# A change to a kernel

A Trainium2 kernel in raw Bass. Each change is traced through the code before it is run; then its result is given, and at the end why.

## The inputs

From the reference program:

~~~python
D_MODEL = 1024
BATCH = 1
SEQ = 256
DEPTH = 2
PLE_DIM = 256
DIFF_HEADS = 8
DIFF_HEAD_DIM = 64
DIFF_V_DIM = 2 * DIFF_HEAD_DIM
MLA_HEADS = 8
MLA_Q_RANK = 384
MLA_KV_RANK = 256
MLA_NOPE_DIM = 64
MLA_ROPE_DIM = 32
MLA_V_DIM = 64
ROPE_THETA = 10000.0
REL_BUCKETS = 32
REL_MAX_DIST = 128
DENSE_FF = 2816
N_EXPERTS = 8
TOP_K = 2
EXPERT_FF = 3584
EXPERT_BLOCK = 128
Q_BLOCK = 128
EPS = 1e-5
DEEPNORM_ALPHA = (2.0 * DEPTH) ** 0.25
DEEPNORM_BETA = (8.0 * DEPTH) ** -0.25
N_DENSE = (DEPTH + 1) // 2
N_MOE = DEPTH // 2
DIFF_Q_COLS = DIFF_HEADS * 2 * DIFF_HEAD_DIM
DIFF_K_COLS = DIFF_HEADS * 2 * DIFF_HEAD_DIM
DIFF_V_COLS = DIFF_HEADS * DIFF_V_DIM
GATE_COLS = 2 * D_MODEL
IN_SIZES = (DIFF_Q_COLS, DIFF_K_COLS, DIFF_V_COLS, MLA_Q_RANK, MLA_KV_RANK, MLA_ROPE_DIM, GATE_COLS)
IN_SPLIT_IDX = [sum(IN_SIZES[:j + 1]) for j in range(len(IN_SIZES) - 1)]
IN_COLS = sum(IN_SIZES)
GRID_W = 64
EPS_2 = 1e-6
A_HEADS = 8
A_KV_HEADS = 2
A_HEAD_DIM = 64
A_BLOCK = 128
def setup_inputs(seed=0):
    out = dict(first_inputs(seed))
    for name, value in second_inputs(seed + 1).items():
        if name != "x":
            out[name + "_2"] = value
    return out
def setup_inputs(seed=0):
    import zlib
    import numpy as np
    out = dict(_drawn_inputs(seed))
    spreads = {}
    factors = {'b_gate': 4.847,
     'diff_subln_g': 3.43,
     'mla_q_norm_g': 4.995,
     'mla_kv_norm_g': 7.088,
     'q_norm_g_2': 8.0,
     'k_norm_g_2': 8.0}
    for name, (base, spread) in spreads.items():
        noise = np.random.default_rng([zlib.crc32(name.encode()), seed]).standard_normal(out[name].shape)
        drawn = base * np.exp(spread * noise) if base else spread * noise
        out[name] = jnp.asarray(drawn.astype(out[name].dtype))
    for name, factor in factors.items():
        out[name] = (out[name] * factor).astype(out[name].dtype)
    return out
~~~

## The kernel

This version passes the check below. Parts that the changes do not touch are left out, as marked.

~~~python
import math
from contextlib import ExitStack
from dataclasses import dataclass
import concourse.bass as bass
from concourse import mybir
from concourse.alu_op_type import AluOpType as ALU
F32 = mybir.dt.float32
F32R = mybir.dt.float32r
I32 = mybir.dt.int32
I16 = mybir.dt.int16
ACT = mybir.ActivationFunctionType
AX = mybir.AxisListType
# ... lines 13 to 19 left out
ALL = slice(None)
PARTS = ((0, 0, 256), (1, 256, 128))
ROUNDS = [(k_, i_) for k_ in range(2) for i_ in range(3)]
JOINT = {("wo", 0, 1): "m0", ("wo", 1, 1): "m1", ("wo2", 0, 1): "f20", ("wo2", 1, 1): "f21", ("dn", 0, 1): "n1",
# ... lines 24 to 27 left out
THIRD = 344
# ... lines 29 to 42 left out
class Counts:
    def __init__(self, new):
        self.new, self.sems, self.n, self.known, self.found = new, {}, {}, None, {}
    def up(self, name, *keys, by=1):
        if name not in self.sems:
            self.sems[name] = self.new(name)
        self.n[name] = self.n.get(name, 0) + by
# ... lines 50 to 58 left out
class Memory:
    def __init__(self, nc, ctx):
# ... lines 61 to 64 left out
        self.ps = [ctx.enter_context(nc.psum_tensor(f"ps{i}", [128, 1024], F32)) for i in range(4)]
# ... lines 66 to 69 left out
        self.xT = hl("xT", [128, 8, 256], ctx, "right")
        self.ident = t("ident", [128, 128])
# ... lines 72 to 209 left out
        self.S = [t(f"S{k}", [128, 2, 4, 64], F32, c) for k in range(2)]
# ... lines 211 to 217 left out
class Gemm:
    def __init__(self, stage, x, W, form, kt, n0, w, needs=()):
        self.stage, self.x, self.form, self.kt, self.n0, self.w, self.needs = stage, x, form, kt, n0, w, needs
        self.split = self.fresh = self.early = None
        if form == "b":
            self.units = [(W, 0, kt, n0 + c, min(256, w - c)) for c in range(0, w, 256)]
        elif form == "m":
            self.units = [(W, k, 2, n0, w) for k in range(0, kt, 2)]
        else:
            self.units = [(W, k, min(4, kt - k), n0, w) for k in range(0, kt, 4)]
class Plan:
# ... lines 229 to 236 left out
        self.units, self.unit, self.end, self.whole, self.before = [], {}, [], [], []
# ... lines 238 to 261 left out
    def mixer(self, i):
        a, m = self.a, self.m
        W = a["w_in"][i]
        xt = [("xT", f"{'xf'[i]}0", 1)]
        job = []
        for nm, n0 in (("q", 0), ("k", 1024)):
            for cb in range(2):
                job += self.gemm((nm, i, cb), "qkv", m.xT, W, "b", 8, n0 + 512 * cb, 512, xt)
        for cb in range(2):
            job += self.gemm(("v", i, cb), "qkv", m.xT, W, "a", 8, 2048 + 512 * cb, 512, xt)
        o = self.order
        far, bias = lambda *n: [("far", k) for k in n], lambda *n: [("bias", k) for k in n]
        cq = self.gemm(("cq", i), "mla", m.xT, W, "a", 8, 3072, 384, xt)
        ck = self.gemm(("ck", i), "mla", m.xT, W, "a", 8, 3456, 288, xt)
# ... lines 276 to 308 left out
        for cb in (2, 3, 0, 1):
            job += self.gemm(("g", i, cb), "gate", m.xT, W, "a", 8, 3744 + 512 * cb, 512, xt)
# ... lines 311 to 338 left out
    def ffn(self, i):
        a, m, o = self.a, self.m, self.order
        xt = [("xT", f"m{i}", 1)]
        pg, pp = [], []
        for cb in range(2):
            if i == 0:
                pg.append(self.gemm(("pg", i, cb), "ple", m.xT, a["w_ple_gate"][i], "a", 8, 512 * cb, 512, xt))
# ... lines 346 to 348 left out
        if i == 0:
            o += pg[0] + pg[1]
            for cb in range(6):
                for nm, W in (("w1", a["dense_w1"][0]), ("w3", a["dense_w3"][0])):
                    o += self.gemm((nm, cb), "ffn", m.xT, W, "b", 8, 512 * cb, min(512, 2816 - 512 * cb), xt)
# ... lines 354 to 356 left out
        else:
            W = a["w_route_gate"]
            pr = [self.gemm(("pr", c), "route", m.xT, W, "a", 8, THIRD * c, THIRD, xt) for c in range(3)]
# ... lines 360 to 384 left out
    def mixer2(self, l):
# ... lines 386 to 388 left out
        xt = [("xT", f"n{l}", 1)]
        din = []
        for j in range(3):
            din.append(self.gemm(("dc", l, j), "conv", m.xT, W, "b", 8, 768 + 512 * j, 512, xt))
        zb = [self.gemm(("zb", l, k), "conv", m.xT, W, "a", 8, 2304 + 272 * k, 272, xt) for k in range(2)]
        job = []
        for col in range(4):
            job += self.gemm(("gm", l, col), "gate", m.xT, W, "a", 8, 2848 + 512 * col, 512, xt)
        o += [("cstart", l)]
        o += self.gemm(("qa", l), "grid", m.xT, W, "a", 8, 0, 512, xt)
        self.gemms["qa", l].split = f"n{l}"
        o += self.gemm(("ka", l), "grid", m.xT, W, "a", 8, 512, 256, xt)
# ... lines 401 to 451 left out
    def ffn2(self, l):
        a, m, o = self.a, self.m, self.order
        o += [("rms", f"f2{l}"), ("fstart", l)]
        xt = [("xT", f"f2{l}", 1)]
        for cb in range(6):
            for k in range(2):
                o += self.gemm(("up", l, cb, k), "ffn2", m.xT, a["w_up_2"][l], "b", 8, 2816 * k + 512 * cb,
# ... lines 459 to 526 left out
class Tensor(Engine):
# ... lines 528 to 568 left out
    def do(self, step):
# ... lines 570 to 572 left out
        elif what == "embed":
            self.e.wait_ge(*self.at("ld", "ident"))
# ... lines 575 to 657 left out
        elif what == "odT":
            self.e.wait_ge(*self.at("odn", a[0]))
            ps, src = self.fill(("odT",) + a, ("odT",) + a), self.m.odn[:, :, :, :].rearrange("p y h n -> p y (h n)")
            for y in range(2):
                for k in range(4):
                    ins = self.e.transpose(ps[:, y * 512 + k * 128:y * 512 + k * 128 + 128], src[:, y, k * 128:k * 128 + 128],
                                           self.m.ident[:, :])
# ... lines 665 to 672 left out
    def joint(self, g):
# ... lines 674 to 676 left out
        ps, (xh, xl) = self.psum(*g), G.x
        for t in range(2):
            c = slice(t * 128, t * 128 + 128)
            for j in (n - 2, n - 1):
                u = self.p.unit[g, j]
                _, k0, kc, n0, w = self.p.units[u]
# ... lines 683 to 694 left out
    def unit(self, g, j):
# ... lines 696 to 703 left out
        _, k0, kc, n0, w = self.p.units[u]
# ... lines 705 to 708 left out
        ps = self.psum(*g)
        early = j == 0 and G.early
        if early:
            self.e.wait_ge(*self.at("hiT", *G.needs[0]))
        elif len(G.needs) == len(G.units):
            self.e.wait_ge(*self.at(*G.needs[j]))
        elif G.split:
            pass
        elif j == 0 and not G.fresh:
            for need in G.needs:
                self.e.wait_ge(*self.at(*need))
        self.e.wait_ge(*self.at("lo", u))
        v = lambda t: t[:, 0:kc * w].rearrange("p (c n) -> p c n", c=kc)
        wh, wl = v(self.m.hi[u % NHL]), v(self.m.lo[u % NHL])
        if G.form == "b":
            for c in range(w // 128):
                o = (n0 - G.n0) // 128 + c
                s = slice(c * 128, c * 128 + 128)
                if j == 0 and c == 0 and G.fresh:
                    out = ps[:, o * 256:o * 256 + 256]
                    for h in range(2):
                        self.e.wait_ge(*self.at("hiT", "xT", G.fresh, 1, h))
                        for k in range(4 * h, 4 * h + 4):
                            self.e.matmul(out, wh[:, k, s], xh[:, k, :], start=(k == 0), stop=False)
                            self.e.matmul(out, wl[:, k, s], xh[:, k, :], start=False, stop=False)
                    self.e.wait_ge(*self.at("xT", G.fresh, 1))
                    for k in range(8):
                        ins = self.e.matmul(out, wh[:, k, s], xl[:, k, :], start=False, stop=(k == 7))
                    continue
                for k in range(kt):
                    ins = self.mm3(ps[:, o * 256:o * 256 + 256], wh[:, k, s], wl[:, k, s], xh[:, k, :], xl[:, k, :],
                                   k == 0, k == kt - 1)
        else:
            tiles = range(2)
            if early:
                for t in range(2):
                    c = slice(t * 128, t * 128 + 128)
                    for k in range(4):
                        self.e.matmul(ps[:, t * 512:t * 512 + w], xh[:, k, c], wh[:, k, :], start=(k == 0), stop=False)
                        self.e.matmul(ps[:, t * 512:t * 512 + w], xh[:, k, c], wl[:, k, :], start=False, stop=False)
                self.e.wait_ge(*self.at(*G.needs[0]))
                for t in range(2):
                    c = slice(t * 128, t * 128 + 128)
                    for k in range(4):
                        ins = self.e.matmul(ps[:, t * 512:t * 512 + w], xl[:, k, c], wh[:, k, :], start=False, stop=False)
                tiles = ()
            for t in tiles:
                c = slice(t * 128, t * 128 + 128)
                if j == 0 and G.split:
                    if t == 1:
                        self.normed(G.split, 1)
                    self.e.wait_ge(*self.at("hiT", "xT", G.split, t, 0))
                    for k in range(4):
                        self.e.matmul(ps[:, t * 512:t * 512 + w], xh[:, k, c], wh[:, k, :], start=(k == 0), stop=False)
                        self.e.matmul(ps[:, t * 512:t * 512 + w], xh[:, k, c], wl[:, k, :], start=False, stop=False)
                    self.e.wait_ge(*self.at("xT", G.split, t, 0))
                    for k in range(4):
                        ins = self.e.matmul(ps[:, t * 512:t * 512 + w], xl[:, k, c], wh[:, k, :], start=False, stop=False)
                    continue
                if j == 1 and G.split:
                    self.e.wait_ge(*self.at("xT", G.split, t))
                for k in range(kc):
                    ins = self.mm3(ps[:, t * 512:t * 512 + w], xh[:, k0 + k, c], xl[:, k0 + k, c], wh[:, k, :],
                                   wl[:, k, :], k0 + k == 0, k0 + k == kt - 1)
                if last and t == 0 and g[0] in ("bd", "od"):
                    ins.then_inc(*self.up("mm_" + G.stage, ("full",) + g + (0,)))
        if last:
            ins.then_inc(*self.up("mm_" + G.stage, ("unit", u), ("full",) + g, ("full",) + g + (1,)))
            self.close(*g)
        else:
            ins.then_inc(*self.up("mm_" + G.stage, ("unit", u)))
    def turned(self, stage, src, key, k0, kc):
        ps = self.fill(key, key)
        for k in range(kc):
            for t in range(2):
                o = (k * 2 + t) * 128
                ins = self.e.transpose(ps[:, o:o + 128], src[:, t, (k0 + k) * 128:(k0 + k + 1) * 128],
                                       self.m.ident[:, :])
        ins.then_inc(*self.up("turned_" + stage, ("full",) + key))
    def normed(self, tag, t):
        if tag[0] == "n" or tag[0:2] == "f2":
            self.tile("ln", self.m.hrm, tag, t, ("rms", tag, t, 0), ("rms", tag, t, 1))
        elif tag != "f1":
# ... lines 792 to 807 stand in the diff
            for t in range(2):
                ins = self.e.transpose(ps[0:dk, (h * 2 + t) * 128:(h * 2 + t + 1) * 128], src[:, t, h0 + h, 0:dk],
                                       self.m.ident[:, :])
        ins.then_inc(*self.up("turned_" + stage, ("full",) + key))
    def distances(self, i):
        e, m, key = self.e, self.m, ("far", i)
        ps = self.fill(key, ("bias", i))
        self.open.add(self.p.slot[key])
        if i == 0:
            e.wait_ge(*self.at("nT"))
            e.wait_ge(*self.at("pick"))
        for j in range(4 if i < 8 else 8):
            k = 16 * i + 4 * j if i < 8 else 32 * (i - 8) + 4 * j
            own = m.pick[:, k:k + 4, :].rearrange("p g j -> p (g j)")
            if i < 8:
                ins = e.matmul(ps[:, 256 * j:256 * j + 256], own, m.nT[:, 0:256], start=True, stop=True)
            else:
                ins = e.matmul(ps[:, 128 * j:128 * j + 128], own, m.nT[:, 256:384], start=True, stop=True)
        ins.then_inc(*self.up("mm_table", ("full",) + key))
    def bias(self, i):
        e, m, ps = self.e, self.m, self.psum("far", i)
        g, dt = m.ge[i % 2], m.dt[:, :, :, :].rearrange("p a x h -> p (a x h)")
        e.wait_ge(*self.at("reach", i))
        if i == 0:
            e.wait_ge(*self.at("dt"))
        for j in range(4 if i < 8 else 8):
            if i < 8:
                for q in range(2):
                    o = 512 * (1 - q) + 64 * j
                    ins = e.matmul(ps[:, o:o + 64], g[:, 256 * j + 128 * q:256 * j + 128 * q + 128], dt, start=True, stop=True)
            else:
                ins = e.matmul(ps[:, 64 * j:64 * j + 64], g[:, 128 * j:128 * j + 128], dt, start=True, stop=True)
        ins.then_inc(*self.up("mm_table", ("full", "bias", i)))
        self.close("far", i)
    def mla_scores(self, i, hp):
        e, m = self.e, self.m
        if hp == 0:
            for nm in ("hTq", "hTk"):
                for h0 in (0, 4):
                    e.wait_ge(*self.at(nm, i, h0))
        ps = self.fill(("ms", i, hp), ("ms", i, hp))
        for q in range(2):
            h = 2 * hp + q
            for part, o, n in PARTS:
                qo = 128 - 128 * part
                ins = e.matmul(ps[:, q * 512 + o:q * 512 + o + n], m.qTm[:, h, qo:qo + 128], m.kTm[:, h, 0:n],
                               start=True, stop=True)
        ins.then_inc(*self.up("mm_mla", ("full", "ms", i, hp)))
    def turn_scores(self, stage, s, key, ready, b, nb):
        self.e.wait_ge(*self.at(*ready))
        ps = self.fill(key, key)
        for q in range(2):
            for k in range(nb):
                ins = self.e.transpose(ps[:, q * 512 + k * 128:q * 512 + k * 128 + 128],
                                       s[:, b, q, k * 128:k * 128 + 128], self.m.ident[:, :])
        ins.then_inc(*self.up("turned_" + stage, ("full",) + key))
    def mla_values(self, i, hp):
        e, m, b = self.e, self.m, hp % 2
        ps = self.fill(("mp", i, hp), ("ob", i, hp))
        e.wait_ge(*self.at("mt", i, hp))
        for q in range(2):
            h = 2 * hp + q
            o = lambda t: ps[:, q * 512 + t * 64:q * 512 + t * 64 + 64]
            e.matmul(o(1), m.pT[:, b, q, 0:128], m.vm[:, 0, h, :], start=True, stop=False)
            e.matmul(o(1), m.pT[:, b, q, 128:256], m.vm[:, 1, h, :], start=False, stop=True)
            ins = e.matmul(o(0), m.pT[:, b, q, 256:384], m.vm[:, 0, h, :], start=True, stop=True)
        ins.then_inc(*self.up("mm_mla", ("full", "mp", i, hp)))
    def diff_scores(self, i, h):
        e, m = self.e, self.m
        if h == 0:
            e.wait_ge(*self.at("ev", "q", i, 1))
            e.wait_ge(*self.at("ev", "k", i, 1))
        ps = self.fill(("ds", i, h), ("ds", i, h))
        for qo, o, n in ((128, 0, 256), (0, 256, 128)):
            for j in range(2):
                r = slice(64 * j, 64 * j + 64)
                ins = e.matmul(ps[:, j * 512 + o:j * 512 + o + n], m.qT[r, h, qo:qo + 128], m.kT[r, h, 0:n],
                               start=True, stop=True)
        ins.then_inc(*self.up("mm_diff", ("full", "ds", i, h)))
    def diff_turn(self, i, h):
        e, m, b = self.e, self.m, h % 2
        ps = self.fill(("dv", i, h), ("oa", i, h))
        self.open.add(self.p.slot["dv", i, h])
        e.wait_ge(*self.at("dw", i, h))
        for k in range(3):
            ins = e.transpose(ps[:, k * 128:k * 128 + 128], m.w[:, b, k * 128:k * 128 + 128], m.ident[:, :])
# ... lines 894 to 896 left out
        ps = self.psum("dv", i, h)
# ... lines 898 to 912 left out
        G, w, ps = self.p.gemms[g], self.weight(g, j), self.psum(*g)
# ... lines 914 to 973 left out
        ps = self.fill(("pos",), ("cnt",))
# ... lines 975 to 984 left out
        ps = self.fill(key, key)
# ... lines 986 to 992 left out
    def lift(self, ex):
        e, m = self.e, self.m
        ps = self.fill(("xe", ex), ("xe", ex, 0), ("xe", ex, 1))
        e.wait_ge(*self.at("xg", ex, 0))
        n = SLOTS if self.tiles == 1 else 128
        for c in range(2):
            for k in range(4 * c, 4 * c + 4):
                ins = e.transpose(ps[:, k * 128:k * 128 + n], m.xg[0:n, 0, k * 128:k * 128 + 128], m.ident[0:n, 0:n])
            ins.then_inc(*self.up("turned_moe", ("full", "xe", ex, c)))
    def upper(self, ex):
        e, m = self.e, self.m
        ps = self.fill(("xu", ex))
# ... lines 1005 to 1007 left out
        for k in range(8):
            ins = e.transpose(ps[:, k * 128:k * 128 + 128], m.xg[:, 1, k * 128:k * 128 + 128], m.ident[:, :])
        ins.then_inc(*self.c.up("mm_low", ("full", "xu", ex)))
        e.wait_ge(*self.at("xu", ex))
    def turn(self, ex):
        e, m = self.e, self.m
        ps = self.fill(("turn", ex), ("selgT", ex))
        e.wait_ge(*self.at("sel", ex))
        for s in range(2):
            for q in range(2):
                o = s * 256 + q * 128
                ins = e.transpose(ps[:, o:o + 128], m.selg[:, q, 96 + s * 128:224 + s * 128], m.ident[:, :])
        ins.then_inc(*self.up("turned_moe", ("full", "turn", ex)))
        ps = self.fill(("turn3", ex), ("selgT", ex))
        for i in range(3):
            for q in range(2):
                o = i * 256 + q * 128
                ins = e.transpose(ps[:, o:o + 128], m.selg[:, q, 32 * i:32 * i + 128], m.ident[:, :])
        ins.then_inc(*self.up("turned_moe", ("full", "turn3", ex)))
    def across(self, ex, cb):
        e, m = self.e, self.m
        ps = self.fill(("ac", ex, cb), ("hTd" if self.tiles == 1 else "hTe", ex, cb))
# ... lines 1030 to 1032 left out
        for k in range(4):
            for t in range(2):
                o = k * 256 + t * 128
                ins = e.transpose(ps[:, o:o + 128], m.hb[:, cb % 2, t, k * 128:k * 128 + 128], m.ident[:, :])
        ins.then_inc(*self.c.up("mm_low", ("full", "ac", ex, cb)))
    def scatter(self, q):
        e, m = self.e, self.m
        ps = self.fill(("sc", q), ("y", q))
        tok = slice(q * 128, q * 128 + 128)
        e.wait_ge(*self.at("combined", q))
        for c in range(2):
            e.matmul(ps[:, 512 * c:512 * c + 512], m.ident[:, :], m.y1[:, q, 512 * c:512 * c + 512], start=True, stop=False,
# ... lines 1045 to 1062 left out
    def conv_turn(self, l, j):
        e, m = self.e, self.m
        key = ("ctr", l, j)
        ps = self.fill(key, key)
        e.wait_ge(*self.at("cv", l, j))
        for q in range(2):
            for k in range(4):
                ins = e.transpose(ps[:, q * 512 + k * 128:q * 512 + k * 128 + 128], m.cv[j][:, k, q * 128:q * 128 + 128],
                                  m.ident[:, :])
        ins.then_inc(*self.up("turned_conv", ("full",) + key))
    def grid_turn(self, l):
        e, m = self.e, self.m
        ps = self.fill(("gTq", l), ("gTq", l))
        for r in range(4):
            for t in range(2):
                o = (r * 2 + t) * 128
                ins = e.transpose(ps[:, o:o + 128], m.qk[:, t, 2 * r:2 * r + 2, :].rearrange("p h n -> p (h n)"),
                                  m.ident[:, :])
        ins.then_inc(*self.up("turned_grid", ("full", "gTq", l)))
        ps = self.fill(("gTk", l), ("gTk", l))
        for g in range(2):
            for t in range(2):
                o = (g * 2 + t) * 128
                ins = e.transpose(ps[:, o:o + 128], m.kk2[:, t, g, :, :].rearrange("p a n -> p (a n)"), m.ident[:, :])
        ins.then_inc(*self.up("turned_grid", ("full", "gTk", l)))
    def grid_scores(self, l, hp):
# ... lines 1089 to 1091 left out
        ps = self.fill(("gs", l, hp), ("gexp", l, hp))
        for o, qo in ((0, 128), (256, 0)):
            for q in range(2):
                r = slice(64 * q, 64 * q + 64)
# ... lines 1096 to 1100 left out
        ps = self.fill(("gp", l, hp), ("ob2", l, hp))
# ... lines 1102 to 1117 left out
    def delta_front(self, what, l, t=0, d=0):
        e, m = self.e, self.m
        key = (what, l, t, d) if what in ("de", "qkT") else (what, l, t) if what != "dd" else (what, l)
        if what == "dd":
# ... lines 1122 to 1126 left out
            for c in range(2):
                r = slice(64 * c, 64 * c + 64)
# ... lines 1129 to 1132 left out
            for c in range(2):
                ins = e.matmul(v(ALL, 512 * c + 64), m.mk[64 * c:64 * c + 64, 2, 0:1].broadcast_to([64, 128]), g(c),
                               start=True, stop=True)
        elif what == "de":
            ps = self.fill(key, ("e0", l, t, d))
            e.wait_ge(*self.at("spread", l, t, d))
            for c in range(2):
                r = slice(64 * c, 64 * c + 64)
                ins = e.matmul(ps[r, 0:512], m.mk[r, 2, :], self.spread(t, d)[r, :], start=True, stop=True)
        elif what == "kq":
# ... lines 1143 to 1145 left out
            for j in range(2):
                for r_ in range(4):
                    ins = e.transpose(ps[:, j * 512 + r_ * 128:j * 512 + r_ * 128 + 128],
                                      m.qkv[:, 1 - j, t, r_ * 128:r_ * 128 + 128], m.ident[:, :])
        elif what == "gram":
# ... lines 1151 to 1153 left out
            for j in range(2):
                for r_ in range(4):
                    for c in range(2):
                        for a_ in range(2):
                            hp, s = slice(64 * a_, 64 * a_ + 64), slice(64 * c, 64 * c + 64)
# ... lines 1159 to 1165 left out
    def blocks_turned(self, ps, src):
        for h in range(8):
            for c in range(2):
                r, s = slice(64 * c, 64 * c + 64), slice(h * 64, h * 64 + 64)
                ins = self.e.matmul(ps[r, s], src[r, s], self.m.mk[r, 3, :], start=True, stop=True)
        return ins
    def turn_pairs(self, out, src):
        for r_ in range(4):
            ins = self.e.transpose(out(r_), src[:, 128 * r_:128 * r_ + 128], self.m.ident[:, :])
# ... lines 1175 to 1207 left out
    def delta_used(self, l, step):
        e, m = self.e, self.m
        ps = self.fill(("u", l, step), ("u", l, step, 1))
        for d in range(2):
            e.wait_ge(*self.at("W", 5, l, step, d))
            e.wait_ge(*self.at("R", l, step, d))
            for h in range(8):
                for c in range(2):
                    r, o = slice(64 * c, 64 * c + 64), 512 * (c ^ d) + h * 64
# ... lines 1217 to 1227 left out
    def delta_scan(self, what, l, step, n):
        e, m, N = self.e, self.m, (l, step, n)
        first, S = step == 0 and n == 0, m.S[n % 2]
        rows = [slice(64 * (n ^ d), 64 * (n ^ d) + 64) for d in range(2)]
        half = lambda h: slice(64 * (h % 2), 64 * (h % 2) + 64)
# ... lines 1233 to 1262 left out
        ps = self.fill(("s2",) + N, ("S",) + N)
# ... lines 1264 to 1285 left out
def half(k):
    return slice(64 * k, 64 * k + 64)
def span(o, n=64):
    return slice(o, o + n)
def bands(ps, n=2):
# ... lines 1291 to 1295 left out
ROWS = [(slice(0, 64), ALL, ALL), (slice(64, 128), 0, 1), (slice(64, 128), 1, 0)]
MIXED = [(0, ALL, slice(0, 4, 3)), (1, 0, 2), (1, 1, 1)]
# ... lines 1298 to 1301 left out
class Scalar(Engine):
# ... lines 1303 to 1322 left out
    def do(self, step):
# ... lines 1324 to 1331 left out
        elif what == "tables":
            e.activation(m.pick[:, :, :], m.ident[:, :].unsqueeze(2).broadcast_to([128, 128, 32]), ACT.Copy) \
# ... lines 1334 to 1375 left out
        elif what == "gates":
            c = slice(2 * a[1], 2 * a[1] + 2)
# ... lines 1378 to 1486 left out
    def product(self, g, G):
# ... lines 1488 to 1496 left out
        ps = self.psum(*g)
# ... lines 1498 to 1512 left out
        elif nm == "uq":
            e.activation(m.qr[:, :, G.n0:G.n0 + G.w], bands(ps)[:, :, 0:G.w], ACT.Copy) \
# ... lines 1515 to 1572 left out
        elif nm == "zb":
# ... lines 1574 to 1576 left out
            to, of = (slice(240, 512), slice(0, 272)) if k else (slice(0, 240), slice(32, 272))
# ... lines 1578 to 1658 left out
    def tile_high(self, tag, t, stage="ln"):
        ps = bands(self.psum("xT", tag, t), 8)
        for c in range(2):
            k = slice(4 * c, 4 * c + 4)
            self.high(stage, ("xT", tag, t, c), ps[:, k, :], self.m.xT[0][:, k, t * 128:t * 128 + 128])
    def rms(self, tag):
        l = int(tag[-1])
        g = ("dn", l - 1) if tag[0] == "n" else ("wo2", l)
        if tag == "n0":
# ... lines 1668 to 1683 left out
    def squares(self, t):
        for c in range(2):
            self.e.wait_ge(*self.at("ln", "f1", t, c))
            self.square("n0", t, c)
# ... lines 1688 to 1691 left out
    def delta(self, what, *a):
        e, m = self.e, self.m
        d = a[-1]
        if what == "dd":
# ... lines 1696 to 1699 left out
            for a_ in range(2):
                hp = slice(64 * a_, 64 * a_ + 64)
# ... lines 1702 to 1741 left out
class Vector(Engine):
# ... lines 1743 to 1764 left out
    def do(self, step):
# ... lines 1766 to 1786 left out
        elif what == "cT":
            for nm, n, dst in (("cqT", 3, m.cqT), ("ckT", 2, m.ckT)):
                key = (nm, a[0])
                self.low("mla", key, bands(self.psum(*key), 4)[:, 0:n, :], dst, (ALL, ALL, ALL))
        elif what == "rope":
            self.rope(a[0])
        elif what == "ms":
            b = a[1] % 2
            mb = m.cmask[:, :].unsqueeze(1).broadcast_to([128, 2, 384])
# ... lines 1796 to 1811 left out
        elif what == "obl":
            key = ("obT", a[0])
            self.low("diff", key, bands(self.psum(*key), 4), m.obT, (ALL, ALL, ALL))
# ... lines 1815 to 1820 left out
        elif what == "oaT":
            self.low("merge", ("oaT",) + a, bands(self.psum("oaT", *a), 4), m.oaT, (ALL, slice(a[1], a[1] + 4), ALL))
        elif what == "mT":
            self.low("merge", ("mT",) + a, bands(self.psum("mT", *a), 4), m.mT,
                     (ALL, slice(4 * a[1], 4 * a[1] + 4), ALL))
        elif what == "ln":
            self.layernorm(a[0])
        elif what == "pT":
            self.low("ple", ("pT",) + a, bands(self.psum("pT", *a), 4)[:, 0:2, :], m.pTe if a[0] == 0 else m.pTe1,
                     (ALL, ALL, ALL))
# ... lines 1831 to 1896 left out
        elif what == "obT2":
            self.low("grid", ("obT2",) + a, bands(self.psum("obT2", *a), 4), m.oaT2, (ALL, ALL, ALL))
# ... lines 1899 to 1906 left out
        elif what == "qkn":
# ... lines 1908 to 1910 left out
            for j in range(2):
                x3 = m.qkv[:, j].rearrange("p t (h n) -> p (t h) n", n=64)
                ins = e.tensor_tensor(x3, x3, m.rs[:, 16 * j:16 * j + 16].unsqueeze(2).broadcast_to([128, 16, 64]), ALU.mult)
# ... lines 1914 to 1926 left out
        elif what == "mdT":
            self.low("merge2", ("mdT",) + a, bands(self.psum("mdT", *a), 4), m.mT2,
                     (ALL, slice(4 * a[1], 4 * a[1] + 4), ALL))
# ... lines 1930 to 1938 left out
    def tables(self):
# ... lines 1940 to 1962 left out
        e.tensor_tensor(m.dtf[:, :, :], self.psum("step")[:, 0:8].unsqueeze(1).broadcast_to([128, 4, 8]),
                        m.own[:, 0:4].unsqueeze(2).broadcast_to([128, 4, 8]), ALU.mult).then_inc(*self.up("d_table"))
# ... lines 1965 to 1969 left out
    def put_bias(self, i):
        e, m, ps = self.e, self.m, self.psum("far", i)
        e.wait_ge(*self.at("full", "bias", i))
        if i < 8:
            k = slice(16 * i, 16 * i + 16)
            dst = m.bias[:, :, :].rearrange("p h (a n) -> p h a n", a=3)[:, :, 0:3:2, k]
            src = bands(ps)[:, :, 0:256].rearrange("p a (n x h) -> p x h a n", x=2, h=8)
            mask = m.cmask[:, :].rearrange("p (a n) -> p a n", a=3)[:, 0:3:2, k].unsqueeze(1).broadcast_to([128, 8, 2, 16])
        else:
            k = slice(128 + 32 * (i - 8), 160 + 32 * (i - 8))
            dst = m.bias[:, :, k]
            src = ps[:, 0:512].rearrange("p (n x h) -> p x h n", x=2, h=8)
            mask = m.cmask[:, k].unsqueeze(1).broadcast_to([128, 8, 32])
# ... lines 1983 to 2034 left out
    def rope(self, i):
# ... lines 2036 to 2040 left out
        for t in range(2):
            for src, nh in ((q4[:, t, :, 64:96], 8), (m.ck[:, t, 256:288].unsqueeze(1), 1)):
                cs = m.cos[:, t, :].unsqueeze(1).broadcast_to([128, nh, 16])
                sn = m.sin[:, t, :].unsqueeze(1).broadcast_to([128, nh, 16])
# ... lines 2045 to 2054 left out
            e.tensor_copy(m.kk[:, t, :, 64:96], m.ck[:, t, 256:288].unsqueeze(1).broadcast_to([128, 8, 32])) \
# ... lines 2056 to 2061 left out
    def heads_out(self, stage, full, sm, ob, key):
# ... lines 2063 to 2066 left out
        for q in range(2):
            po = bands(self.psum(*full))[:, :, (1 - q) * 64:(1 - q) * 64 + 64]
            oo = ob[:, 1 - q, 128 * hp:128 * hp + 128].rearrange("p (m n) -> p m n", m=2)
            rb = sm[:, b, q::2].unsqueeze(2).broadcast_to([128, 2, 64])
# ... lines 2071 to 2087 left out
    def diff_scores(self, i, h):
# ... lines 2089 to 2091 left out
        bb = m.bias[:, h, :].unsqueeze(1).broadcast_to([128, 2, 384])
# ... lines 2093 to 2111 left out
    def diff_norm(self, i):
# ... lines 2113 to 2122 left out
        e.tensor_tensor(o16, o16, r.unsqueeze(2).broadcast_to([128, 16, 128]), ALU.mult).then_inc(*self.up("d_diff"))
        e.wait_ge(*self.prev)
        e.wait_ge(*self.at("ld", "sg", i))
        e.tensor_tensor(o16, o16, m.sg[:, :].unsqueeze(1).broadcast_to([128, 16, 128]), ALU.mult) \
            .then_inc(*self.up("d_diff", ("dnorm", i)))
    def layernorm(self, tag):
# ... lines 2129 to 2135 left out
        for t in range(2):
# ... lines 2137 to 2157 left out
            if tag == "f1" and t:
                self.rms_tile("n0", 0)
# ... lines 2160 to 2162 left out
            for c in range(2):
                k = slice(512 * c, 512 * c + 512)
# ... lines 2165 to 2174 left out
        xx, ps = (m.y0 if g[0] == "w2" else m.x)[:, t, 512:1024], bands(self.psum(*g))[:, t, :]
# ... lines 2176 to 2181 left out
    def tile_low(self, tag, t, stage="ln"):
        ps = bands(self.psum("xT", tag, t), 8)
        for c in range(2):
            k = slice(4 * c, 4 * c + 4)
            self.low(stage, ("xT", tag, t, c), ps[:, k, :], self.m.xT, (ALL, k, slice(t * 128, t * 128 + 128)),
                     *([("xT", tag, t)] if c else []))
    def product(self, g, G):
# ... lines 2189 to 2193 left out
        ps = self.psum(*g)
# ... lines 2195 to 2211 left out
        cols = slice(512 * g[-1], 512 * g[-1] + 512)
# ... lines 2213 to 2245 left out
        elif nm == "w3":
# ... lines 2247 to 2252 left out
            self.low("ffn", ("hT", cb), m.tmp[:, 0:n].rearrange("p (k n) -> p k n", n=256), m.hT,
                     (ALL, slice(4 * cb, 4 * cb + G.w // 128), ALL))
# ... lines 2255 to 2284 left out
    def gated(self, c):
        e, m = self.e, self.m
        o, n0 = (8, 0) if c == 0 else (0, THIRD * c - 8)
        gE, cols = m.gE1[:, :, o:THIRD], slice(n0, n0 + THIRD - o)
# ... lines 2289 to 2299 left out
    def rank(self):
# ... lines 2301 to 2303 left out
        rb = m.rv[:, :].unsqueeze(1).broadcast_to([128, 2, 8])
        wide = lambda x_: x_.unsqueeze(2).broadcast_to([128, 2, 8])
        for s in range(2):
            e.tensor_reduce(m.mm[:, s, :], m.lgt[:, :, :], AX.X, ALU.max).then_inc(*self.up("d_route"))
            e.wait_ge(*self.prev)
            e.tensor_tensor(m.ky[:, :, :], m.lgt[:, :, :], wide(m.mm[:, s, :]), ALU.is_equal).then_inc(*self.up("d_route"))
# ... lines 2310 to 2314 left out
            e.tensor_tensor(m.oh[:, s, :, :], rb, wide(m.kx[:, :]), ALU.is_equal).then_inc(*self.up("d_route"))
# ... lines 2316 to 2327 left out
    def places(self):
        e, m = self.e, self.m
        rb = m.rv[:, :].unsqueeze(1).broadcast_to([128, 2, 8])
# ... lines 2331 to 2361 left out
    def route(self):
        e, m = self.e, self.m
        wide = lambda x_: x_.unsqueeze(2).broadcast_to([128, 2, 8])
        e.wait_ge(*self.at("g12s"))
        e.tensor_tensor(m.gz[:, :, :], m.g12[:, 1:3, :], m.off7[:, :, :], ALU.mult)
        for s in range(2):
            ins = e.tensor_tensor(m.oh[:, s, :, :], m.oh[:, s, :, :], wide(m.g12[:, 1 + s, :]), ALU.mult)
# ... lines 2369 to 2374 left out
        ps = self.psum("pos")
# ... lines 2376 to 2398 left out
    def rms(self, tag):
# ... lines 2400 to 2402 left out
        for t in range(2):
            if tag != "n0":
# ... lines 2405 to 2407 left out
            if tag != "n0" or t:
                self.rms_tile(tag, t)
        self.tile_low(tag, 1)
        if tag != "n0":
            self.more()
    def rms_tile(self, tag, t):
# ... lines 2414 to 2422 left out
        for c in range(2):
            k = slice(512 * c, 512 * c + 512)
            e.scalar_tensor_tensor(m.hrm[:, t, k], m.x[:, t, k], r, m.gn[:, k], ALU.mult, ALU.mult) \
                .then_inc(*self.up("d_ln", ("rms", tag, t, c), ("rms", tag, t)))
    def head_norm(self, sem, key, x3, n, g, sq, o, scale, post, done, first=()):
# ... lines 2428 to 2434 left out
        e.tensor_tensor(x3, x3, r.unsqueeze(2).broadcast_to([128, n, 64]), ALU.mult).then_inc(*self.up(sem, done))
        if g is not None:
            e.wait_ge(*self.prev)
            e.tensor_tensor(x3, x3, g.unsqueeze(1).broadcast_to([128, n, 64]), ALU.mult).then_inc(*self.up(sem, done))
# ... lines 2439 to 2466 left out
    def grid_rope(self, l, t):
# ... lines 2468 to 2471 left out
        tb = lambda k: m.gr[:, t, k, :].rearrange("p (a n) -> p a n", a=2).unsqueeze(1).broadcast_to([128, 10, 2, 16])
# ... lines 2473 to 2484 left out
        e.tensor_copy(m.kk2[:, t], m.qk[:, t, 8:10, :].unsqueeze(2).broadcast_to([128, 2, 2, 64])) \
            .then_inc(*self.up("d_grid", ("grope", l, t)))
    def beta(self, l, k):
        e, m = self.e, self.m
        dl = m.bd[:, :, 16:32]
        dtb = m.al[:, 1, :].unsqueeze(1).broadcast_to([128, 2, 16])
        alb = m.al[:, 0, :].unsqueeze(1).broadcast_to([128, 2, 16])
# ... lines 2492 to 2507 left out
    def delta(self, what, *a):
        e, m, K = self.e, self.m, a[-3:]
        l, d = a[0], a[-1]
        wide = lambda x_, n=64: x_.unsqueeze(2).broadcast_to([128, 8, n])
        heads = lambda x_: x_.rearrange("p (h n) -> p h n", h=8)
        mask = lambda k: m.mk[:, k, :].unsqueeze(1).broadcast_to([128, 8, 64])
        sm = lambda k, t, d_: m.dsm[:, k, t, 8 * d_:8 * d_ + 8]
        if what == "dd":
            ps = self.psum("dd", l)
            v = lambda r, o: ps[r, o:o + 32].rearrange("p (t n) -> p t n", t=2)
            chunks = [(slice(64 * c, 64 * c + 64), 512 * c) for c in range(2)]
# ... lines 2519 to 2528 left out
        elif what == "de":
# ... lines 2530 to 2533 left out
            e.tensor_tensor(heads(m.E[d]), heads(self.psum("de", *a)[:, 0:512]), wide(sm(0, t, d)), ALU.subtract) \
# ... lines 2535 to 2557 left out
        elif what == "dr":
# ... lines 2559 to 2561 left out
            e.tensor_tensor(m.R[d][:, :, 0:64], vh, wide(m.bd[:, t, 8 * d:8 * d + 8]), ALU.mult)
            e.tensor_tensor(m.R[d][:, :, 64:128], kh, wide(sm(3, t, d)), ALU.mult).then_inc(*self.up("d_delta", ("R",) + K))
        else:
            for d in range(2):
                t, K = a[1] ^ d, a + (d,)
                e.wait_ge(*self.at("full", "lu", 5, *K))
                e.tensor_tensor(heads(m.Q[d][:, :]), heads(m.qkv[:, 0, t, :]), wide(sm(1, t, d)), ALU.mult) \
                    .then_inc(*self.up("d_delta", ("qf",) + K))
    def delta_scan(self, what, l, step, n):
# ... lines 2571 to 2573 left out
        before = (l, step, 0) if n else (l, 0, 1)
        if what == "s1":
# ... lines 2576 to 2586 left out
            for d in range(2):
                g = m.gt[:, n ^ d, step ^ d, 4 * d:4 * d + 4].unsqueeze(2).broadcast_to([128, 4, 64])
# ... lines 2589 to 2591 left out
        ps = self.psum("s2", *N)
# ... lines 2593 to 2638 left out
    def hidden_low(self, l, cb):
        n = min(512, 2816 - 512 * cb) // 128
        self.low("ffn2", ("hT2", l, cb), self.m.co[cb % 2][1][:, 0:n, :], self.m.hT2, (ALL, slice(4 * cb, 4 * cb + n), ALL))
class Pool(Engine):
# ... lines 2643 to 2661 left out
    def rows(self, key, dst, src, n):
        self.load(key, dst, src.broadcast_to([128, n]))
# ... lines 2664 to 2673 left out
    def do(self, step):
# ... lines 2675 to 2748 left out
        elif what == "rms" and a[0] == "n0":
            e.wait_ge(*self.at("full", "e2", 7))
            self.rows(("gn", "n0"), m.gn[:, :], w["norm_mix_g_2"][0:1, :], 1024)
# ... lines 2752 to 2764 left out
        elif what == "cstart":
            l = a[0]
            e.wait_ge(*self.at("xT", f"n{l}", 1))
# ... lines 2768 to 2775 left out
        elif what == "dd":
# ... lines 2777 to 2781 left out
            for t in range(2):
                for d in range(2):
                    e.tensor_tensor(self.spread(t, d).rearrange("p (h n) -> p h n", h=8),
                                    m.bd[:, t, 16 + 8 * d:24 + 8 * d].unsqueeze(2).broadcast_to([128, 8, 64]),
                                    m.mk[:, 1 - d, :].unsqueeze(1).broadcast_to([128, 8, 64]), ALU.mult) \
# ... lines 2787 to 2791 left out
        elif what == "zn":
# ... lines 2793 to 2796 left out
            e.tensor_tensor(zs, zs, m.ng[:, :].unsqueeze(1).broadcast_to([128, 16, 64]), ALU.mult) \
# ... lines 2798 to 2805 left out
        elif what == "kd":
# ... lines 2807 to 2810 left out
            e.tensor_tensor(heads(m.kd[d][:, :]), heads(m.qkv[:, 1, t, :]),
                            m.dsm[:, 2, t, 8 * d:8 * d + 8].unsqueeze(2).broadcast_to([128, 8, 64]), ALU.mult) \
                .then_inc(*self.up("p_delta", ("kd",) + a))
        elif what == "fstart":
            l = a[0]
            e.wait_ge(*self.at("xT", f"f2{l}", 1))
# ... lines 2817 to 2824 left out
    def delta_decayed(self, l, t, d):
# ... lines 2826 to 2828 left out
        e.tensor_tensor(heads(m.A[t][d][:, :]), heads(m.A[t][d][:, :]),
                        m.bd[:, t, 8 * d:8 * d + 8].unsqueeze(2).broadcast_to([128, 8, 64]), ALU.mult) \
            .then_inc(*self.up("p_delta", ("Ab", l, t, d)))
    def delta_mask(self, k, l, step, d):
# ... lines 2833 to 2844 left out
        e.tensor_tensor(heads(m.E[d] if k else self.first_inverse(K)), heads(m.A[t][d][:, :]),
                        m.mk[:, 4 + 6 * d + k, :].unsqueeze(1).broadcast_to([128, 8, 64]), ALU.mult) \
            .then_inc(*self.up("p_delta", (("E", k) if k else ("M0",)) + K))
class Sync(Engine):
# ... lines 2849 to 2851 left out
    def run(self):
        e, m, p = self.e, self.m, self.p
        e.dma_start(m.ident[:, :], self.a["c_ident"]).then_inc(*self.c.up("ident", ("ld", "ident"), by=16))
# ... lines 2855 to 2875 left out
def program(nc, a, out):
    with ExitStack() as ctx:
# ... lines 2878 to 2880 left out
        a["units"] = nc.dram_tensor("in_units_dram", (size,), F32, kind="ExternalInput").ap()
# ... lines 2882 to 2904 left out
def laid_out(units):
    import numpy as np
    rows = [W[k0 * 128:(k0 + kc) * 128, n0:n0 + w].reshape(kc, 128, w).transpose(1, 0, 2).reshape(-1)
            for W, k0, kc, n0, w in units]
# ... lines 2909 to 2977 left out
~~~

## The check

Each version is built for the chip and then run in the instruction-level simulator with its race detector on. The run must end, and the outputs must be finite and agree with the reference within bounds. A version can fail by a data race, a semaphore race, a deadlock, NaN or inf, wrong values, a read of memory that it has not written, or a refusal by the build. The simulator fills memory that was never written with NaN and refuses most reads of bytes that still belong to an earlier tile.

## Change 1, to the kernel above

~~~diff
--- before.py
+++ after.py
@@ -792,16 +792,28 @@
             self.tile("ln", self.m.x, tag, t, *([("ld", "x", t)] * 2 if tag == "x0" else [("ln", tag, t, c) for c in range(2)]))
     def tile(self, stage, src, tag, t, *ready):
         ps = self.fill(("xT", tag, t), ("xT", tag, t))
-        self.awake(ps, {("n0", 0): 8, ("f20", 1): 3, ("f21", 1): 3}.get((tag, t), 0))
+        self.awake(ps, {("n0", 0): 5, ("f20", 1): 2, ("f21", 1): 2}.get((tag, t), 0))
         for c in range(2):
             self.e.wait_ge(*self.at(*ready[c]))
             for k in range(4 * c, 4 * c + 4):
                 ins = self.e.transpose(ps[:, k * 128:k * 128 + 128], src[:, t, k * 128:k * 128 + 128], self.m.ident[:, :])
             ins.then_inc(*self.up("turned_" + stage, ("full", "xT", tag, t, c)))
     def awake(self, ps, n):
-        wide = self.m.ident[:, :].unsqueeze(1).broadcast_to([128, 4, 128])
-        for k in range(n):
-            self.e.matmul(ps[:, 0:512], self.m.ident[:, :], wide, start=True, stop=True)
+        x = self.m.xT[0]
+        flat = x[:, :, :].rearrange("p k n -> p (k n)")
+        one = flat[:, 0:512]
+        forms = [(ps[:, 0:512], one), (ps[:, 0:512], flat[:, 0:1024].rearrange("p (n a) -> p a n", a=2)[:, 0, :]),
+                 (ps[:, :].rearrange("p (a n) -> p n a", a=2)[:, 0:256, :], one),
+                 (ps[:, 0:512], x[:, 0, 0:128].unsqueeze(1).broadcast_to([128, 4, 128])),
+                 (ps[:, 0:512], flat[:, 0:512].rearrange("p (a b) -> p b a", b=16)),
+                 (ps[:, 0:256], flat[:, 0:256])]
+        for k in range(n if n < 4 else 0):
+            for j in range(2):
+                for out, moving in forms[j:j + 1]:
+                    self.e.matmul(out, x[:, 0, 0:128], moving, start=True, stop=True)
+        for out, moving in (forms[0:1]+forms[3:4]) if n > 4 else ():
+            for j in range(n):
+                self.e.matmul(out, x[:, j % 2, 0:128], moving, start=True, stop=True)
     def heads(self, stage, src, key, h0, hc, dk):
         ps = self.fill(key, key)
         for h in range(hc):
~~~

### Trace

1. Hunk inventory.
 - `tile`: the counts passed to `awake` go from 8, 3, 3 to 5, 2, 2 for ("n0",0), ("f20",1), ("f21",1). Target is the `ps` just filled for ("xT", tag, t), a [128,1024] F32 tensor of two banks.
 - `awake`: the operands change from `self.m.ident` to `x = self.m.xT[0]`, the high half of `xT`, shape [128,8,256]. A list `forms` of six pairs is built. One loop runs for n below 4, another for n above 4. No semaphore is added or removed.

2. Which matmuls are emitted for n = 5 (n0, tile 0)? The first loop is `range(0)`. The second takes `forms[0:1]+forms[3:4]`, each five times, so ten matmuls. Stationary is `x[:, j % 2, 0:128]`, so j = 0, 2, 4 read k = 0 and j = 1, 3 read k = 1, columns 0 to 127. Moving is `flat[:, 0:512]`, which is k = 0 and 1 with all 256 columns, then `x[:, 0, 0:128]` broadcast to [128,4,128]. Both outputs are `ps[:, 0:512]`, 512 fp32, exactly one bank.

3. Which are emitted for n = 2 (f20 and f21, tile 1)? k = 0, 1 and j = 0, 1 give `forms[0:1]` then `forms[1:2]`, twice, so four matmuls. Stationary is `x[:, 0, 0:128]` always. Form 0 moves k = 0, 1. Form 1 moves `flat[:, 0:1024]` split as (n a) with a = 2, keeping a = 0: 512 elements at step 2, covering k = 0 to 3, even columns. Forms 2, 4 and 5 are built but never issued. Form 2 slices a [128,512,2] view, so building it is harmless.

4. Are the operands legal? `unit` already passes `xh[:, k, c]` as stationary in form "a" and `xh[:, k, :]` as moving in form "b", so the dtype is accepted in both roles. Both operands now come from one tensor, so their dtypes match. Contraction is 128 on both sides, the stationary is 128 columns wide, and each moving operand has 512 elements. Later dimensions step inside a partition. The removed code also paired a [128,4,128] moving view with the flat 512 output. No refusal shows here.

5. Does garbage remain in `ps`? Each dummy has `start=True, stop=True` and writes columns 0 to 511. The loop in `tile` then transposes k = 0 to 7 into columns 0 to 1023, overwriting every dummy column. The Trainium skill (PSUM) says VectorE and ScalarE do not change the written bits, and no accumulation follows in this tile. TensorE matmuls complete in program order, so the transposes land last. The values are sums of products of finite activations and are discarded.

6. Was `xT[0]` written before the n0 dummies? Earlier layers fill it: route gemms carry `xt = [("xT", f"m{i}", 1)]`, and `unit` waits on those needs before reading. Hence TensorE has seen the last fill, tag m1, before n0. Never-written bytes are not the problem.

7. Can the n0 refill overlap the n0 dummies? `tile_high` for ("n0",0) reads PSUM announced by ("full","xT","n0",0,c). That increment hangs on the last transpose of each half, issued after all ten dummies. Matmuls complete in order, so the dummies' reads finish before Scalar can write `xT[0]`. The n0 call closes on `ins.then_inc(*self.up("turned_" + stage, ("full", "xT", tag, t, c)))`.

8. The same question for ("f20",1). This call is tile 1, so tile 0 of the same tag has already been transposed. Sequence on TensorE:
 - tile 0: wait rms f20 0 0; transposes k = 0 to 3; inc full xT f20 0 0; wait rms f20 0 1; transposes k = 4 to 7; inc full xT f20 0 1.
 - tile 1: `fill`, four dummies, wait rms f20 1 0, transposes.

 Scalar runs `self.high(stage, ("xT", tag, t, c), ps[:, k, :], self.m.xT[0][:, k, t * 128:t * 128 + 128])`. With t = 0, c = 0 this writes `xT[0][:, 0:4, 0:128]`, triggered by full xT f20 0 0.

9. Do the bytes meet? The stationary `x[:, 0, 0:128]` is k = 0, columns 0 to 127, wholly inside that write. Form 0 adds k = 1, and form 1 adds the even columns of k = 2 and 3. So all four dummies read what Scalar is writing from tile 0. The c = 1 write covers k = 4 to 7 and is not touched.

10. Does a wait order the Scalar write before the dummies? The completion key is ("hiT","xT",tag,t,c). In `tile` the waits are `self.e.wait_ge(*self.at(*ready[c]))`, with ready set to ("rms", tag, t, 0) and ("rms", tag, t, 1). Those are Vector increments from `rms_tile`, whose printed write takes `m.x` and `m.gn` into `m.hrm` and does not use `xT`. The wait on rms f20 0 1 does fall between the c = 0 transposes and the dummies, but it says nothing about Scalar's copy of tile 0. The rms f20 1 c waits come after the dummies.

11. Could `fill` supply the order? It has to wait for an earlier occupant of the new slot. Tile 0 holds its own psum tensor, and tile 1 fills another among four. A release of an older occupant does not show that Scalar finished copying tile 0. The body of `fill` is left out.

12. Could the opposite order hold, dummies before the Scalar write? The write needs only full xT f20 0 0, raised before the dummies are issued. Nothing holds it for them, so neither direction is closed.

13. Might a hiT wait sit between the two `normed` calls for f20? For the n tags, the split path in `unit` does wait hiT tile 0 and then calls `self.normed(G.split, 1)`. For f2 tags the gemms are form "b", and the fresh path in `unit` waits only `("hiT", "xT", G.fresh, 1, h)`, after both tiles. The caller that issues the f20 tiles, likely `joint` or `do`, is partly left out, so a wait there cannot be excluded. No printed line has one. With `ident` as operand none was needed, since it is loaded once under ("ld","ident").

14. f21 repeats steps 8 to 12 with l = 1. The PSUM side stays ordered in both, since the dummies write the slot that `fill` has just handed over.

15. Weighing. Deadlock and semaphore faults have no source, as no wait or increment changed. Legality, final values and initialisation close in steps 4 to 6. What stays open is TensorE reading `xT[0][:, 0:4, 0:128]` while Scalar writes the high half of tile 0 for f20, then again for f21. The values read are discarded, so outputs would not reveal it, but a race detector would. The forecast is a data race on `xT[0]`, first at f20. The remaining doubt is the left-out caller.

Verdict before the run: it fails with a data race (chance of passing: 13 in 100).

### Result

The version failed with a data race.

~~~text
RaceCondition: Single-core race (core 0)
WRITE(xTh_13) without proper synchronization with prior op READ(xTh_13) which is PE instruction #14986, but this WRITE is only synchronized with PE instructions through #14978.
Prior Instruction I-28657 :  PE Matmult out=[dt.float32@ps1_set:[[1024, 128], [1, 512]]] in=[dt.float32r@xTh_13_set:[[2048, 128], [2, 512]], dt.float32r@xTh_13_set:[[2048, 128], [1, 128]]] start_tensor_calc=True stop_tensor_calc=True tile_size=(128, 128) tile_position=(0, 0) 
Current Instruction I-3671 : ACT Activation wait:S[turned_ln]>=21 out=[dt.float32r@xTh_13_set:[[2048, 128], [256, 4], [1, 128]]] in=[dt.float32@ps2_set:[[1024, 128], [1, 512]], 0, 1, 0] func=ActivationFunctionType.Copy  update:S[hi_ln]++1
~~~

## Trying a fix

Steps 8 to 10 found it. The ACT write of [256, 4] by [1, 128] is the tile 0, c = 0 high half. PE #14978 fits the last transpose before it; four transposes and four dummies later, #14986 is the step-2 form 1 read, writing ps1 while ACT copies from ps2. A wait on that high half must precede the dummies.

~~~diff
--- before.py
+++ after.py
@@ -793,4 +793,6 @@
     def tile(self, stage, src, tag, t, *ready):
         ps = self.fill(("xT", tag, t), ("xT", tag, t))
+        if t == 1 and tag in ("f20", "f21"):
+            self.e.wait_ge(*self.at("hiT", "xT", tag, 0, 0))
         self.awake(ps, {("n0", 0): 5, ("f20", 1): 2, ("f21", 1): 2}.get((tag, t), 0))
         for c in range(2):
~~~

The wait places the tile 0 write of k = 0 to 3 before all four dummies, for f20 and f21. The c = 1 write touches k = 4 to 7, which they do not read, and tile 1's writes follow transposes issued after them. The new risk is a deadlock, if Scalar held that copy for tile 1's transposes. The split path already waits on the same kind of key before tile 1, so that is unlikely. Chance of passing: 88 in 100.

The patched version passed the check.

The run confirms that the wait on `("hiT", "xT", tag, 0, 0)` removes the race and adds no deadlock; the patched version was not run on a chip. It cures the fault: the only high-half bytes that tile 0's copy shares with the dummies are written before they read. All dummies and their `xT[0]` operands stay. Their overlap with Scalar's first-half copy is given up. The f21 wait was not tested alone. The body of `high` is left out, so that the waited key is raised by this copy is taken from its printed call, from the matching waits in `unit` and from `update:S[hi_ln]++1` on the write in the message.

## Why change 1 failed

The message gives the rule: a write must be ordered after the earlier read, and the increment it waits for came before that read. Ordering the write first serves as well, which is the direction the patch takes. Before the change the dummies read `self.m.ident`, which nothing rewrites at this point.

On a chip the outputs would not suffer by the code: a mixed read affects only products in `ps[:, 0:512]`, which the later in-order transposes overwrite.

The trace in hindsight. The real cause was found. Steps 8 to 10 and 12 decided it.

Step 13 has one false phrase: the fresh path "waits only" on the `hiT` keys. It also has `self.e.wait_ge(*self.at("xT", G.fresh, 1))`. This does not change the finding.

Steps 11 and 13 left `fill` and the caller open. The message settles both for this pair: no order covered the write against the dummy. Step 14's repeat at f21 was not seen to fail, since the failing run names one pair and the patched version has the wait at both tags. Steps 6 and 7 on n0 agree with the patched version, which still reads `xT[0]` there and passed.

To carry over. When a discarded warm-up matmul is moved from a constant to a live buffer, check each call site for the engine that refills that buffer. It is enough that the increment that releases the refill hangs on a matmul or transpose issued after the warm-up reads, as at n0, or that a wait on the finished refill comes before them, as the patch adds between tiles 0 and 1 of f20.
